# A change to a kernel

A Trainium2 kernel in Tile. Each change is traced through the code before it is run; then its result is given, and at the end why.

## The inputs

From the reference program:

~~~python
D_MODEL = 1024
BATCH = 1
SEQ = 512
DEPTH = 1
SB_HEADS = 8
SB_HEAD_DIM = 64
SB_WIDTH = SB_HEADS * SB_HEAD_DIM
Q_BLOCK = 128
CONV_WIDTH = D_MODEL // 2
CONV_K = 3
MEM_LEN = 256
MEM_HEADS = 4
MEM_HEAD_DIM = D_MODEL // MEM_HEADS
FFN_HIDDEN = -(-8 * D_MODEL // (3 * 256)) * 256
EPS = 1e-6
IN_SPLITS = (SB_WIDTH, SB_WIDTH, SB_WIDTH, CONV_WIDTH, CONV_WIDTH, CONV_WIDTH, D_MODEL, D_MODEL)
IN_WIDTH = sum(IN_SPLITS)
GRID_W = 64
CTX_LEN = 256
N_MIXERS = 2
N_MOD = 6
NORM_EPS = 1e-6
NA_HEADS = 16
NA_HEAD_DIM = D_MODEL // NA_HEADS
NA_WIN_H = 8
NA_WIN_W = 16
HY_FILTER_WIDTH = 64
HY_EMB_DIM = 33
HY_BANDS = (HY_EMB_DIM - 1) // 2
HY_SHORT_WIDTH = 3
HY_DECAY_TARGET = 1e-2
HY_SHORT_DECAY_PCT = 0.3
HY_LONG_DECAY_PCT = 1.5
D_FF = 2816
FFN_CONV_WIDTH = 3
_drawn_inputs = setup_inputs
def setup_inputs(seed=0):
    out = dict(first_inputs(seed))
    for name, value in second_inputs(seed + 1).items():
        if name != "x":
            out[name + "_2"] = value
    return out
def setup_inputs(seed=0):
    import zlib
    import numpy as np
    out = dict(_drawn_inputs(seed))
    spreads = {}
    factors = {'norm_mem_q': 8.0,
     'norm_mem_kv': 7.546,
     'l0_norm1_2': 8.0,
     'l0_na_q_gain_2': 8.0,
     'l0_na_k_gain_2': 8.0,
     'l0_na_rpb_2': 8.0,
     'l0_ffn_conv_b_2': 29.532,
     'l0_norm2_2': 7.713}
    for name, (base, spread) in spreads.items():
        noise = np.random.default_rng([zlib.crc32(name.encode()), seed]).standard_normal(out[name].shape)
        drawn = base * np.exp(spread * noise) if base else spread * noise
        out[name] = __import__('jax').numpy.asarray(drawn.astype(out[name].dtype))
    for name, factor in factors.items():
        out[name] = (out[name] * factor).astype(out[name].dtype)
    return out
~~~

## The kernel

This version passes the check below. Parts that the changes do not touch are left out, as marked.

~~~python
import contextlib
import numpy as np
import concourse.bacc as bacc
import concourse.bass as bass
import concourse.tile as tile
from concourse import mybir
from concourse.bass_utils import run_bass_kernel_spmd
F32 = mybir.dt.float32
F32R = mybir.dt.float32r
AF = mybir.ActivationFunctionType
ALU = mybir.AluOpType
AX = mybir.AxisListType
PSUM = bass.MemoryType.PSUM
D = 1024
KT = 8
T = 512
HID = 2816
NH = HID // 128
EPS = 1e-6
NEG = -1e30
VECS = [
    ("norm_mix", 8), ("norm_mem_q", 8), ("norm_mem_kv", 8), ("norm_ffn", 8), ("norm_final", 8),
    ("conv0", 4), ("conv1", 4), ("conv2", 4),
    ("norm1", 8), ("norm2", 8), ("c", 8), ("c_ctx", 8), ("b_mod", 48),
    ("qg", 1), ("kg", 1),
    ("cw0", 22), ("cw1", 22), ("cw2", 22), ("cb", 22),
]
VOFF = {}
_n = 0
for _name, _w in VECS:
    VOFF[_name] = (_n, _w)
    _n += _w
NVEC = _n
BANKS = {"lin": 3, "att": 4, "o": 1}
TAGS = {"x": 8, "mv": 16, "qk": 14, "v": 16, "A": 8, "P": 8, "pt": 6, "t": 9}
PACE = 2.29
PACE0 = 1.0
AHEAD = 3
LATE = 4
LAG = 2
STEP = 2
SB0 = 2.0
SB = 0.52
ADA_J = 2.6
ADA_M = 3.4
FILL = [("p", 1), ("p", 2), ("v", 1), ("p", 3), ("p", 4), ("v", 2), ("p", 5), ("p", 6), ("v", 3), ("p", 7)]
HIDDEN = ["qk"] * 7 + ["v"] * 4
def shape_constants():
    p = np.arange(128)
    ident = np.eye(128, dtype=np.float32)
    mean = np.full((128, 128), 1.0 / D, np.float32)
    block = np.where(p[:, None] // 64 == p[None, :] // 64, 1.0 / 64, 0.0).astype(np.float32)
    tri = np.where(p[:, None] >= p[None, :], -1.0, 0.0).astype(np.float32)
    neg = np.full((128, 128), -1.0, np.float32)
    emean = np.full((128, 128), EPS / D, np.float32)
    return np.concatenate([ident, mean, block, emean, tri, neg], axis=1)
def bias_index():
    pos = (np.arange(64) - 8) % 64
    queries = [np.arange(0, 16), np.arange(16, 32), np.arange(48, 64)]
    keys = [pos[0:32], pos[16:48], np.r_[pos[0:16], pos[48:64]]]
    blocks = []
    for qc, kc in zip(queries, keys):
        qc, kc = np.repeat(qc, 8)[:, None], np.repeat(kc, 8)[None, :]
        r = np.arange(8)
        qr, kr = np.tile(r, 16)[:, None], np.tile(r, 32)[None, :]
        start = np.clip(qc - 8, 0, 48)
        inside = (kc >= start) & (kc < start + 16)
        blocks.append(np.where(inside, (kr - qr + 7) * 31 + (kc - qc + 15), 15 * 31))
    return np.concatenate(blocks, axis=1)
def stationary(w):
    k, m = w.shape
    return w.reshape(k // 128, 128, m // 128, 128).transpose(2, 0, 1, 3)
def chunks(tiles):
    t = tiles.reshape(-1, 8, 128, 128)
    return np.ascontiguousarray(t.transpose(0, 2, 1, 3).reshape(-1, 128, 1024))
def moving(w, width, kper):
    k, m = w.shape
    t = w.reshape(k // (128 * kper), kper, 128, m // width, width).transpose(3, 0, 2, 1, 4)
    return np.ascontiguousarray(t.reshape(-1, 128, kper * width))
def feature_major(a):
    return np.ascontiguousarray(a.T.reshape(KT, 128, -1))
def layout(inp):
    g = {n: np.asarray(a) for n, a in inp.items()}
    out = {"x": feature_major(g["x"][0]), "mem": feature_major(g["mem"][0]), "ctx": feature_major(g["ctx_2"][0])}
    w_in = g["w_in"][0]
    s_in = stationary(w_in)
    out["w_qk"] = chunks(np.stack([s_in[0:4], s_in[4:8]], axis=1))
    out["w_v"] = moving(w_in[:, 1024:1536], 512, 2)
    out["w_conv"] = chunks(np.stack([s_in[12:16], s_in[20:24], s_in[16:20]], axis=1))
    out["w_gb"] = chunks(s_in[32:40])
    out["w_gate"] = chunks(np.concatenate(
        [stationary(g["w_branch_b"][0]), s_in[24:32], stationary(g["w_branch_a"][0])], axis=1))
    out["w_mix"] = chunks(stationary(g["w_mix_out"][0]))
    out["w_mem_q"] = chunks(stationary(g["w_mem_q"][0]))
    out["w_mem_k"] = chunks(stationary(g["w_mem_kv"][0][:, :1024]))
    out["w_mem_v"] = moving(g["w_mem_kv"][0][:, 1024:], 512, 2)
    out["w_mem_o"] = chunks(stationary(g["w_mem_o"][0]))
    def ffn_in(w):
        s = stationary(w)
        return chunks(np.stack([s[:NH], s[NH:]], axis=1))
    def ffn_out(w):
        s = stationary(w)
        return chunks(np.stack([s[:, :11], s[:, 11:]], axis=0))
    out["w_f1i"] = ffn_in(g["w_ffn_in"][0])
    out["w_f1o"] = ffn_out(g["w_ffn_out"][0])
    out["w_mod"] = np.ascontiguousarray(g["l0_w_mod_2"].reshape(8, 128, 6, 1024).transpose(2, 0, 1, 3))
    qkv = g["l0_na_w_qkv_2"]
    s_qkv = stationary(qkv)
    out["w_nqk"] = chunks(np.stack([s_qkv[8:16], s_qkv[0:8]], axis=1))
    out["w_nv"] = moving(qkv[:, 2048:], 256, 4)
    s_o = stationary(g["l0_na_w_o_2"])
    out["w_no"] = chunks(np.concatenate([s_o[:, :6].reshape(48, 128, 128), s_o[:, 6:].reshape(16, 128, 128)]))
    out["w_f2i"] = ffn_in(g["l0_ffn_w_up_2"])
    out["w_f2o"] = ffn_out(g["l0_ffn_w_down_2"])
    rpb = g["l0_na_rpb_2"].reshape(16, 15 * 31)
    rpb = np.concatenate([rpb, np.full((16, 1), NEG, np.float32)], axis=1)
    out["bias"] = np.ascontiguousarray(rpb[:, bias_index()])
    cw, cw2 = g["conv_w"][0], g["l0_ffn_conv_w_2"]
    vec = {
        "norm_mix": g["norm_mix"], "norm_mem_q": g["norm_mem_q"], "norm_mem_kv": g["norm_mem_kv"],
        "norm_ffn": g["norm_ffn"], "norm_final": g["norm_final"],
        "conv0": cw[0], "conv1": cw[1], "conv2": cw[2],
        "norm1": g["l0_norm1_2"], "norm2": g["l0_norm2_2"], "c": g["c_2"], "c_ctx": g["c_ctx_2"],
        "b_mod": g["l0_b_mod_2"],
        "qg": np.concatenate([g["l0_na_q_gain_2"]] * 2), "kg": np.concatenate([g["l0_na_k_gain_2"]] * 2),
        "cw0": cw2[0], "cw1": cw2[1], "cw2": cw2[2], "cb": g["l0_ffn_conv_b_2"],
    }
    out["vec"] = np.ascontiguousarray(
        np.concatenate([vec[n].reshape(w, 128).T for n, w in VECS], axis=1))
    out["const"] = shape_constants()
    return out
class Body:
    def __init__(self, tc, i, o, pools):
        self.tc, self.nc, self.i, self.o = tc, tc.nc, i, o
        self.cp, self.mp, self.wp, self.sp, self.pp, self.dp = pools
        self.turn = 0
        self.lin_tags = ["lin", "att"]
    def t(self, tag, dt=F32, cols=512):
        return self.mp.tile([128, cols], dt, tag=tag, bufs=TAGS[tag], padded_shape=[128, 512], name=tag)
    def small(self, cols):
        return self.sp.tile([128, cols], F32, tag="sm", bufs=24, padded_shape=[128, 8], name="sm")
    def bank(self, tag):
        return self.pp.tile([128, 512], F32, tag=tag, bufs=BANKS[tag], name=tag)
    def lin(self):
        self.turn += 1
        return self.bank(self.lin_tags[self.turn % len(self.lin_tags)])
    def att(self):
        return self.bank("att")
    def vec(self, name, j=0):
        a, w = VOFF[name]
        return self.V[:, a + j:a + j + 1]
    def mm(self, out, lhs, rhs, start, stop):
        return self.nc.tensor.matmul(out, lhs, rhs, start=start, stop=stop, skip_group_check=True)
    def chunk(self, src):
        nc = self.nc
        raw = self.wp.tile([128, 1024], F32, tag="raw", bufs=2, name="raw")
        nc.sync.dma_start(raw, src)
        wh = self.wp.tile([128, 1024], F32R, tag="wh", bufs=3, name="wh")
        nc.scalar.copy(wh, raw)
        wl = self.wp.tile([128, 1024], F32R, tag="wl", bufs=3, name="wl")
        nc.vector.tensor_sub(wl, raw, wh.bitcast(F32))
        return wh, wl
    def spread(self, src, tag):
        nc = self.nc
        raw = self.wp.tile([128, 1024], F32, tag="raw", bufs=2, name="raw")
        nc.sync.dma_start(raw, src)
        res = []
        for e in range(2):
            hi, lo = self.split(raw[:, e * 512:e * 512 + 512], tag)
            res += [(hi[:, s:s + 128], lo[:, s:s + 128]) for s in range(0, 512, 128)]
        return res
    def stream(self, name, ahead=False):
        src = self.i[name]
        state = {"c": -1, "w": None, "n": 0}
        if ahead:
            state["c"], state["w"] = 0, self.chunk(src[0])
        def nxt():
            c, off = divmod(state["n"], 8)
            if c != state["c"]:
                state["c"], state["w"] = c, self.chunk(src[c])
            state["n"] += 1
            s = slice(off * 128, off * 128 + 128)
            return state["w"][0][:, s], state["w"][1][:, s]
        return nxt
    def three(self, out, w, m, start, stop):
        (wh, wl), (mh, ml) = w, m
        self.mm(out, wh, mh, start, False)
        self.mm(out, wh, ml, False, False)
        self.mm(out, wl, mh, False, stop)
    def linear(self, nxt, mv, n=512):
        P = self.lin()
        for k in range(len(mv)):
            self.three(P[:, :n], nxt(), mv[k], k == 0, k == len(mv) - 1)
        return P
    def split(self, src, tag, n=512):
        nc = self.nc
        hi = self.t(tag, F32R, n)
        nc.scalar.copy(hi, src)
        lo = self.t(tag, F32R, n)
        nc.vector.tensor_sub(lo, src, hi.bitcast(F32))
        return hi, lo
    def split_scaled(self, src, col, tag, n=512):
        nc = self.nc
        hi = self.t(tag, F32R, n)
        nc.scalar.activation(hi, src, AF.Copy, scale=col)
        lo = self.t(tag, F32R, n)
        nc.vector.scalar_tensor_tensor(out=lo, in0=src, scalar=col, in1=hi.bitcast(F32),
                                       op0=ALU.mult, op1=ALU.subtract)
        return hi, lo
    def m2rstd(self, v, out, tmp, eps=EPS):
        nc = self.nc
        nc.scalar.activation(out, v, AF.Ln, bias=self.eps if eps == EPS else self.eps2)
        nc.scalar.activation(out, out, AF.Exp, scale=-0.5)
        last = nc.scalar.activation(tmp, out, AF.Square)
        nc.vector.scalar_tensor_tensor(out=tmp, in0=v, scalar=eps, in1=tmp, op0=ALU.add, op1=ALU.mult)
        nc.vector.scalar_tensor_tensor(out=out, in0=tmp, scalar=-3.0, in1=out, op0=ALU.add, op1=ALU.mult)
        return last
    def sumsq(self, tiles, n=512, cols=None):
# ... lines 219 to 231 left out
    def mean(self, acc, n=512):
        V = self.att()
        self.mm(V[:, :n], self.c_mean, acc, True, True)
        return V[:, :n]
    def rstd(self, v, n=512, tag="t", eps=EPS, last=False):
        nc = self.nc
        r = self.t(tag, F32, n)
        tmp = self.t("t", F32, n)
        norm = self.m2rstd(v, r, tmp, eps)
        nc.vector.tensor_scalar(r, r, -0.5, None, op0=ALU.mult)
        return (r, norm) if last else r
    def after(self, later, earlier):
        self.tc.add_manual_dep(later.ins, earlier.ins.name,
                               mybir.DependencyInfo(mybir.DependencyClass.NoSync, mybir.DependencyReason.DATA),
                               reason="table order")
    def tables(self):
        self.tc.keep_in_program_order(self.nc.scalar.preload_act_table_set("natural_log_exp_and_others"))
    def setup(self):
        nc, i = self.nc, self.i
        eps = self.cp.tile([128, 1], F32, name="eps")
        nc.vector.memset(eps, EPS)
        self.eps = eps
        start = self.cp.tile([128, 1], F32, name="start")
        nc.scalar.copy(start, eps)
        self.tables()
        self.V = self.cp.tile([128, NVEC], F32, name="V")
        nc.sync.dma_start(self.V, i["vec"])
        self.X = []
        for k in range(KT):
# ... lines 261 to 263 left out
            if k == 0:
                self.w_qk = self.stream("w_qk", True)
        eps2 = self.cp.tile([128, 1], F32, name="eps2")
        nc.vector.memset(eps2, EPS * EPS)
        self.eps2 = eps2
        ones = self.cp.tile([128, 1], F32, name="ones")
        nc.vector.memset(ones, 1.0)
        self.ones = ones
        g = self.cp.tile([128, 2], F32, name="g")
# ... lines 273 to 275 left out
        self.mods = self.cp.tile([128, 64], F32, name="mods")
    def constants(self):
        nc, i = self.nc, self.i
        C = self.cp.tile([128, 512], F32, name="C")
        nc.sync.dma_start(C, i["const"][:, 0:512])
        S = self.t("t", F32, 256)
        nc.sync.dma_start(S, i["const"][:, 512:768])
        self.ident, self.c_mean, self.c_block, self.c_emean = (C[:, j:j + 128] for j in range(0, 512, 128))
        R = self.cp.tile([128, 256], F32R, name="R")
        nc.scalar.copy(R, S)
        self.tri, self.neg = R[:, 0:128], R[:, 128:256]
    def adaln(self):
        nc = self.nc
        late = None
        for v in range(6):
            srcs = [(0, 0)] + ([(1, 48)] if v < 2 else [])
            for half in range(2):
                accs = [self.t("pt") for _ in srcs]
                for k in range(KT):
                    if k == LATE and late:
                        self.adaln_columns(*late)
                    w = self.t("t")
# ... lines 298 to 308 left out
    def adaln_columns(self, v, half, srcs, accs):
        nc = self.nc
        b = VOFF["b_mod"][0] + v * 8 + half * 4
        for (src, off), acc in zip(srcs, accs):
            P = self.att()
            for j in range(4):
                nc.tensor.transpose(P[:, j * 128:j * 128 + 128], acc[:, j * 128:j * 128 + 128], self.ident)
            o = off + v * 8 + half * 4
            m = self.mods[:, o:o + 4]
            nc.vector.tensor_reduce(m, P.rearrange("p (j k) -> p j k", j=4), axis=AX.X, op=ALU.add)
            nc.vector.tensor_add(m, m, self.V[:, b:b + 4])
    def mod(self, v, k, ctx=False):
        o = (48 if ctx else 0) + v * 8 + k
        return self.mods[:, o:o + 1]
# ... lines 323 to 350 left out
    def causal(self, a):
        self.nc.gpsimd.affine_select(out=a, in_=a, pattern=[[1, 128]], compare_op=ALU.is_gt, fill=0.0, base=0,
                                     channel_multiplier=-1)
    def sb_values(self, h, st, oacc):
        nc = self.nc
        z, sp = st["z"], st["sp"]
        O = self.bank("o")
        parts = []
        def apply(kb):
            v = self.SV[kb][h // 4][:, (h % 4) * 128:(h % 4) * 128 + 128]
            for n, a in enumerate(parts[kb]):
                self.mm(O[:, kb * 128:512], v, a, kb == 0 and n == 0, n == 1)
        for kb in (3, 2, 1, 0):
            for kk in range(kb, 4):
# ... lines 365 to 385 left out
    def fold(self, O, oacc, odd):
        nc = self.nc
        tmp = self.t("t")
        nc.scalar.copy(tmp[0:64], O[64:128])
        nc.vector.tensor_add(oacc[odd * 64:odd * 64 + 64], O[0:64], tmp[0:64])
    def stacks(self, hi, lo, n, tag, both):
        nc = self.nc
        res = []
        for e in range(2):
            s = slice(e * 64, e * 64 + 64)
            if both:
                a, b = self.t(tag, F32R, n), self.t(tag, F32R, n)
                for half in range(2):
                    d = slice(half * 64, half * 64 + 64)
                    nc.sync.dma_start(a[d].bitcast(F32), hi[s].bitcast(F32))
                    nc.sync.dma_start(b[d].bitcast(F32), lo[s].bitcast(F32))
                res.append((a, b))
            else:
                a = self.t(tag, F32R, n)
                nc.sync.dma_start(a[0:64].bitcast(F32), hi[s].bitcast(F32))
                nc.sync.dma_start(a[64:128].bitcast(F32), lo[s].bitcast(F32))
                res.append(a)
        return res
    def mix(self):
        nc, i = self.nc, self.i
        mv = [self.split_scaled(self.X[k], self.vec("norm_mix", k), "mv") for k in range(KT)]
        w_qk = self.w_qk
        self.lin_tags = ["lin"]
        def q_unit(dst, P=None):
            if P is None:
                P = self.linear(w_qk, mv)
            q = self.t("t")
            nc.vector.scalar_tensor_tensor(out=q, in0=P, scalar=0.125, in1=r, op0=ALU.mult, op1=ALU.mult)
            dst["q"] = self.stacks(*self.split(q, "t"), 512, "qk", True)
        def k_unit(dst, P=None):
            if P is None:
                P = self.linear(w_qk, mv)
            k = self.t("t")
            nc.vector.tensor_mul(k, P, r)
            dst["k"] = self.stacks(*self.split(k, "t"), 512, "qk", False)
        pairs = [{} for _ in range(4)]
        Pq = self.linear(w_qk, mv)
        Pk = self.linear(w_qk, mv)
        self.constants()
        wv = [self.chunk(i["w_v"][0])]
        r = self.rstd(self.mean(self.sumsq(self.X)))
        q_unit(pairs[0], Pq)
        k_unit(pairs[0], Pk)
        Pc = self.att()
        for tt in range(4):
            nc.tensor.transpose(Pc[:, tt * 128:tt * 128 + 128], r[:, tt * 128:tt * 128 + 128], self.ident)
        rc = self.small(4)
        nc.vector.tensor_copy(rc, Pc[:, 0:512:128])
        Ps = [self.bank(t) for t in ("lin", "att", "att", "att")]
        for c in range(4):
            wh, wl = wv.pop() if wv else self.chunk(i["w_v"][c])
            for kk in range(2):
                k = c * 2 + kk
                s = slice(kk * 512, kk * 512 + 512)
                for tt in range(4):
                    ts = slice(tt * 128, tt * 128 + 128)
                    self.three(Ps[tt], (mv[k][0][:, ts], mv[k][1][:, ts]), (wh[:, s], wl[:, s]), k == 0, k == 7)
        self.SV = []
        for tt in range(4):
            both = []
            for g in range(2):
                V = self.t("v", F32R)
# ... lines 453 to 463 left out
        def conv_units(j):
            P = self.linear(w_conv, mv)
# ... lines 466 to 468 left out
            P = self.linear(w_conv, mv)
# ... lines 470 to 477 left out
            P = self.linear(w_conv, mv)
# ... lines 479 to 482 left out
        def fill_units():
            for pair in range(4):
                if pair < 3:
                    q_unit(pairs[pair + 1])
                    yield
                    k_unit(pairs[pair + 1])
                    yield
                yield from conv_units(pair)
                if pair < 3:
                    yield
            for j in range(KT):
                P = self.linear(w_gb, mv)
# ... lines 495 to 501 left out
        def scores(h):
            p = pairs[h // 2]
            state[h] = {}
            return self.sb_scores(p["k"][h % 2], *p["q"][h % 2], state[h])
        for _ in scores(0):
            pass
        due = [0]
        def pace(n):
            due[0] += n
            while due[0] > 0 and next(fill, 0) is None:
                due[0] -= 1
        pace(SB0)
        for h in range(8):
            if h % 2 == 0:
                o = self.t("t")
            a = scores(h + 1) if h < 7 else iter(())
            for _ in self.sb_values(h, state.pop(h), o):
                next(a, None)
                pace(SB)
            for _ in a:
                pass
            if h % 2:
                oa.append(self.split(o, "v"))
        for _ in fill:
            pass
        self.lin_tags = ["lin", "att"]
        self.memory_norm()
        for j, m in enumerate(mb):
# ... lines 530 to 534 left out
        for j in range(KT):
            m = mb[j]
            P = self.linear(w_gate, yb)
            nc.vector.tensor_mul(m, P, m)
            P = self.linear(w_gate, mv)
# ... lines 540 to 542 left out
            P = self.linear(w_gate, oa)
# ... lines 544 to 552 left out
        for j in range(KT):
            P = self.linear(w_mix, merged)
            nc.vector.tensor_add(self.X[j], self.X[j], P)
    def memory_norm(self):
        nc, i = self.nc, self.i
        M = []
# ... lines 559 to 575 left out
    def memory(self):
# ... lines 577 to 580 left out
        K = []
        for j in range(KT):
            P = self.linear(w_k, mm, 256)[:, :256]
# ... lines 584 to 589 left out
        MV = [[None] * 2 for _ in range(2)]
        for half in range(2):
            Ps = [self.lin() for _ in range(2)]
            for c in range(4):
                wh, wl = self.chunk(i["w_mem_v"][half * 4 + c])
                for kk in range(2):
                    k = c * 2 + kk
                    s = slice(kk * 512, kk * 512 + 512)
                    for tt in range(2):
                        ts = slice(tt * 128, tt * 128 + 128)
                        self.three(Ps[tt], (mm[k][0][:, ts], mm[k][1][:, ts]), (wh[:, s], wl[:, s]), k == 0, k == 7)
            for tt in range(2):
                MV[tt][half] = self.split(Ps[tt], "v")
# ... lines 603 to 607 left out
        def query(h):
            q = []
            for d in range(2):
                P = self.linear(w_q, xq)
                t = self.t("t")
                nc.vector.scalar_tensor_tensor(out=t, in0=P, scalar=0.0625, in1=r, op0=ALU.mult, op1=ALU.mult)
                q.append(self.split(t, "qk"))
            qs_[h] = q
        def scores(h):
            q = qs_.pop(h)
            S = [self.att(), self.att()]
            for qb in range(4):
                dst = S[qb // 2][:, qb % 2 * 256:qb % 2 * 256 + 256]
                qs = slice(qb * 128, qb * 128 + 128)
                for d in range(2):
                    self.three(dst, (q[d][0][:, qs], q[d][1][:, qs]), K[h * 2 + d], d == 0, d == 1)
            Pr = []
            for b in range(2):
# ... lines 626 to 640 left out
        def values(h):
            Pr = Pr_.pop(h)
            PT = []
            for kt in range(2):
                P = self.att()
# ... lines 646 to 650 left out
            for d in range(2):
                P = self.att()
                for kt in range(2):
                    c0 = h % 2 * 256 + d * 128
                    vh, vl = MV[kt][h // 2]
                    self.three(P, (vh[:, c0:c0 + 128], vl[:, c0:c0 + 128]), PT[kt], kt == 0, kt == 1)
                os_.append(self.split(P, "A" if h < 2 else "qk"))
        self.lin_tags = ["lin"]
        query(0)
        query(1)
# ... lines 661 to 666 left out
        values(3)
        self.lin_tags = ["lin", "att"]
        w_o = self.stream("w_mem_o")
        for j in range(KT):
            P = self.linear(w_o, os_)
            nc.vector.tensor_add(self.X[j], self.X[j], P)
    def ffn1(self):
        self.tables()
        nc = self.nc
        xf = [self.split_scaled(self.X[k], self.vec("norm_ffn", k), "mv") for k in range(KT)]
        r, norm = self.rstd(self.mean(self.sumsq(self.X)), last=True)
        self.silu_c = self.cp.tile([128, 16], F32, name="silu_c")
        a, _ = VOFF["c"]
        self.after(nc.scalar.activation(self.silu_c, self.V[:, a:a + 16], AF.Silu), norm)
        w_i, w_o = self.stream("w_f1i"), self.stream("w_f1o")
        ada = self.adaln()
        due = [0.0]
        def pace(us):
            due[0] += us
            while due[0] > 0:
                due[0] -= next(ada, due[0])
        for half in range(2):
            hid = []
            for j in range(11):
                tag = HIDDEN[j]
                P = self.linear(w_i, xf)
                g = self.t("t")
                nc.vector.tensor_mul(g, P, r)
                nc.scalar.activation(g, g, AF.Silu)
                P = self.linear(w_i, xf)
                nc.vector.tensor_mul(g, g, r)
                nc.vector.tensor_mul(g, P, g)
                hid.append(self.split(g, tag))
                pace(ADA_J)
            if half:
                for _ in ada:
                    pass
                self.tables()
                acc, acc2 = self.t("pt"), self.t("pt")
            for m in range(KT):
                P = self.linear(w_o, hid)
                x = self.X[m]
                nc.vector.tensor_add(x, x, P)
                pace(ADA_M)
                if half:
                    for a, s in ((acc2, self.vec("norm_final", m)), (acc, 1.0)):
                        if m == 0:
                            nc.scalar.activation(a, x, AF.Square, scale=s)
                        else:
                            q = self.t("t")
                            nc.scalar.activation(q, x, AF.Square, scale=s)
                            nc.vector.tensor_add(a, a, q)
            if not half:
                self.context()
        self.acc, self.acc2 = acc, acc2
    def context(self):
        self.tables()
        nc, i = self.nc, self.i
        scale1 = self.cp.tile([128, 16], F32, name="scale1")
        a = VOFF["norm1"][0]
        nc.vector.scalar_tensor_tensor(out=scale1[:, 8:16], in0=self.mods[:, 56:64], scalar=1.0,
                                       in1=self.V[:, a:a + 8], op0=ALU.add, op1=ALU.mult)
        nc.vector.scalar_tensor_tensor(out=scale1[:, 0:8], in0=self.mods[:, 8:16], scalar=1.0,
                                       in1=self.V[:, a:a + 8], op0=ALU.add, op1=ALU.mult)
        b = VOFF["norm_final"][0]
        nc.vector.scalar_tensor_tensor(out=scale1[:, 0:8], in0=scale1[:, 0:8], scalar=-0.5,
                                       in1=self.V[:, b:b + 8], op0=ALU.mult, op1=ALU.mult)
        Cx = []
        for k in range(0, KT, 2):
            t = self.t("P")
            for e in range(2):
                nc.sync.dma_start(t[:, e * 256:e * 256 + 256], i["ctx"][k + e])
                Cx.append(t[:, e * 256:e * 256 + 256])
        rm = self.rstd(self.mean(self.sumsq(Cx, 256), 256), 256)
        hc = []
        for k in range(KT):
            nc.vector.scalar_tensor_tensor(out=Cx[k], in0=Cx[k], scalar=scale1[:, 8 + k:9 + k], in1=rm,
                                           op0=ALU.mult, op1=ALU.mult)
            if k % 2 == 0:
                hi2, lo2 = self.t("A", F32R), self.t("A", F32R)
            s = slice(k % 2 * 256, k % 2 * 256 + 256)
            nc.scalar.activation(hi2[:, s], Cx[k], AF.Identity, bias=self.mod(0, k, True))
            nc.vector.scalar_tensor_tensor(out=lo2[:, s], in0=Cx[k], scalar=self.mod(0, k, True),
                                           in1=hi2[:, s].bitcast(F32), op0=ALU.add, op1=ALU.subtract)
            hc.append((hi2[:, s], lo2[:, s]))
        self.hc, self.scale1 = hc, scale1
    def neighbourhood(self):
        self.tables()
        nc, i = self.nc, self.i
        hc, scale1 = self.hc, self.scale1
        def group_weights(g):
            return self.chunk(i["w_nv"][g * 2]), self.chunk(i["w_nv"][g * 2 + 1])
        w_qk = self.stream("w_nqk")
        pairs = [{} for _ in range(8)]
        groups = [{} for _ in range(4)]
        groups[0]["w"] = group_weights(0)
        pairs[0]["w"] = [w_qk() for _ in range(KT)]
        V = self.att()
        self.mm(V, self.c_mean, self.acc2, True, False)
        self.mm(V, self.c_emean, self.acc, False, True)
        r1 = self.t("t")
        self.m2rstd(V, r1, self.t("t"), EPS * EPS)
        hn = []
        scaled = {}
        for k in range(1, KT, 2):
            scaled[k] = self.t("P")
            nc.scalar.activation(scaled[k], self.X[k], AF.Copy, scale=scale1[:, k:k + 1])
        for k in range(KT):
            t = self.t("t")
            for c0, c1 in ((0, 56), (56, 64)):
                j0 = (c0 + 8) % 64
                tv = t[:, j0 * 8:(j0 + c1 - c0) * 8].rearrange("p (c r) -> p c r", r=8)
                xv, rv = (a.rearrange("p (r c) -> p c r", r=8)[:, c0:c1] for a in (scaled.get(k, self.X[k]), r1))
                if k in scaled:
                    nc.gpsimd.tensor_mul(tv, xv, rv)
                else:
                    nc.vector.scalar_tensor_tensor(out=tv, in0=xv, scalar=scale1[:, k:k + 1], in1=rv,
                                                   op0=ALU.mult, op1=ALU.mult)
            hi, lo = self.t("mv", F32R), self.t("mv", F32R)
            nc.scalar.activation(hi, t, AF.Identity, bias=self.mod(0, k))
            nc.vector.scalar_tensor_tensor(out=lo, in0=t, scalar=self.mod(0, k), in1=hi.bitcast(F32),
                                           op0=ALU.add, op1=ALU.subtract)
            hn.append((hi, lo))
        def headnorm(P, n, gcol, turn=0):
            a, b = self.t("t", F32, n), self.t("t", F32, n)
            nc.scalar.activation(a, P[:, :n], AF.Square)
            V = self.att()[:, :n]
            self.mm(V, self.c_block, a, True, True)
            self.m2rstd(V, b, a)
            for d0, d1, s0 in ((0, n - turn, turn), (n - turn, n, 0))[:2 if turn else 1]:
                nc.vector.scalar_tensor_tensor(out=a[:, d0:d1], in0=P[:, s0:s0 + d1 - d0], scalar=gcol,
                                               in1=b[:, s0:s0 + d1 - d0], op0=ALU.mult, op1=ALU.mult)
            return self.split(a, "t", n)
        def weights():
            return [w_qk() for _ in range(KT)]
        def kc_unit(p):
            P = self.lin()
            for k in range(KT):
                self.three(P[:, :256], p["w"][k], hc[k], k == 0, k == KT - 1)
                if k % STEP == STEP - 1 and k < KT - 1:
                    yield 0.36 * STEP
            hi, lo = headnorm(P, 256, self.kg)
            c2 = self.t("qk", F32R)
            p["c"] = [c2[:, 0:256], c2[:, 256:512]]
            for e in range(2):
                s = slice(e * 64, e * 64 + 64)
                nc.sync.dma_start(p["c"][e][0:64].bitcast(F32), hi[s].bitcast(F32))
                nc.sync.dma_start(p["c"][e][64:128].bitcast(F32), lo[s].bitcast(F32))
            yield 0.36 * STEP
        def k_unit(p):
            P = self.lin()
            for k in range(KT):
                self.three(P, p["w"][k], hn[k], k == 0, k == KT - 1)
                if k % STEP == STEP - 1 and k < KT - 1:
                    yield 0.72 * STEP
            p["k"] = self.stacks(*headnorm(P, 512, self.kg), 512, "qk", False)
            yield 0.72 * STEP
        def q_unit(p):
            P = self.lin()
            for k in range(KT):
                self.three(P, w_qk(), hn[k], k == 0, k == KT - 1)
                if k % STEP == STEP - 1 and k < KT - 1:
                    yield 0.72 * STEP
            p["q"] = self.stacks(*headnorm(P, 512, self.qg, 64), 512, "qk", True)
            yield 0.72 * STEP
        def v_unit(g, n):
            d = groups[g]
            if n == 0:
                if "w" not in d:
                    d["w"] = group_weights(g)
                d["v"] = []
            src, tt = (hc, n) if n < 2 else (hn, n - 2)
            P = self.lin()[:, 0:256]
            ts = slice(tt * 128, tt * 128 + 128)
            for k in range(KT):
                w = d["w"][k // 4]
                s = slice(k % 4 * 256, k % 4 * 256 + 256)
                self.three(P, (src[k][0][:, ts], src[k][1][:, ts]), (w[0][:, s], w[1][:, s]), k == 0, k == 7)
                if k % STEP == STEP - 1 and k < KT - 1:
                    yield 0.33 * STEP
            V = self.t("v", F32R)
            v4 = V.rearrange("p (h two d) -> p h two d", h=4, two=2)
            sv = P.rearrange("p (h d) -> p h d", h=4)
            nc.scalar.copy(v4[:, :, 0, :], sv)
            nc.vector.tensor_sub(v4[:, :, 1, :], sv, v4[:, :, 0, :].bitcast(F32))
            d["v"].append(V)
            yield 0.33 * STEP
        def outer(a):
            return a.rearrange("p (a s) -> p a s", s=128)[:, 0:4:3, :]
        def soft(h, st):
            p = pairs[h // 2]
            (Q1, Q2), K, KC = p["q"][h % 2], p["k"][h % 2], p["c"][h % 2]
            b01 = self.t("v")
            nc.sync.dma_start(b01, i["bias"][h, :, 0:512])
            b3 = self.t("v", F32, 256)
            nc.sync.dma_start(b3, i["bias"][h, :, 512:768])
            bias = [b01[:, 0:256], b01[:, 256:512], b01[:, 256:512], b3]
            m, nm, mc, ss = (self.small(4) for _ in range(4))
            st["P"] = []
            for b in range(4):
                A = self.att()
                keys = K[:, b * 128:b * 128 + 256] if b < 3 else outer(K)
                for dst, kv in ((A[:, 256:512], KC), (A[:, 0:256], keys)):
                    self.mm(dst, Q1[:, b * 128:b * 128 + 128], kv, True, False)
                    self.mm(dst, Q2[:, b * 128:b * 128 + 128], kv, False, True)
                mb, mcb, nmb, sb = (x[:, b:b + 1] for x in (m, mc, nm, ss))
                nc.vector.tensor_reduce(mcb, A[:, 256:512], axis=AX.X, op=ALU.max)
                nc.vector.tensor_tensor_reduce(out=A[:, 0:256], in0=A[:, 0:256], in1=bias[b], op0=ALU.add,
                                               op1=ALU.max, scale=1.0, scalar=mcb, accum_out=mb)
                nc.vector.tensor_scalar(nmb, mb, -1.0, None, op0=ALU.mult)
                P = self.t("P")
                nc.scalar.activation(P, A, AF.Exp, bias=nmb, accum_out=sb)
                nc.vector.reciprocal(sb, sb)
                nc.vector.tensor_scalar(P, P, sb, None, op0=ALU.mult)
                st["P"].append(P)
                yield
        def apply(h, st, oacc):
            P0, P1, P2, P3 = st["P"]
            V = groups[h // 4]["v"]
            def c(p, j):
                return p[:, j * 128:j * 128 + 128]
            O = self.bank("o")
            plan = [
                ([c(p, 2) for p in st["P"]], [(V[0], O, 0)]),
                ([c(p, 3) for p in st["P"]], [(V[1], O, 0)]),
                ([c(P0, 0), c(P3, 0), c(P0, 1), c(P1, 0)], [(V[2], outer(O), 0), (V[3], O[:, 0:256], 256)]),
                ([c(P1, 1), c(P2, 0), c(P2, 1), c(P3, 1)], [(V[4], O[:, 128:384], 0), (V[5], O[:, 256:512], 256)]),
            ]
            first, late = True, None
            for part in plan + [None]:
                if part:
                    P = self.att()
                    for j, a in enumerate(part[0]):
                        nc.tensor.transpose(P[:, j * 128:j * 128 + 128], a, self.ident)
                    done = (self.split(P, "pt"), part[1])
                if late:
                    pt, uses = late
                    n = 512 // len(uses)
                    for v, dst, p0 in uses:
                        v = v[:, (h % 4) * 128:(h % 4) * 128 + 128]
                        for a in pt:
                            self.mm(dst, v, a[:, p0:p0 + n], first, False)
                            first = False
                late = done
                if part:
                    yield
            self.fold(O, oacc, h % 2)
            yield
        for unit in (v_unit(0, 0), v_unit(0, 1), kc_unit(pairs[0]), v_unit(0, 2), v_unit(0, 3), v_unit(0, 4),
                     v_unit(0, 5), k_unit(pairs[0]), q_unit(pairs[0])):
            for _ in unit:
                pass
        self.lin_tags = ["lin"]
        rf = self.rstd(self.mean(self.acc))
        spill = self.dp.tile([KT, 128, 512], F32, name="spill")
        for k in range(KT):
            nc.scalar.activation(self.X[k], self.X[k], AF.Copy, scale=self.vec("norm_final", k))
            nc.gpsimd.tensor_mul(self.X[k], self.X[k], rf)
            nc.sync.dma_start(spill[k], self.X[k])
        def pair_units(pair):
            p = pairs[pair]
            p["w"] = weights()
            yield from kc_unit(p)
            yield from k_unit(p)
            yield from q_unit(p)
        def group_units(g):
            for n in range(6):
                yield from v_unit(g, n)
        w_o = self.stream("w_no")
        os_, heads = [], []
        self.X = []
        def out_units():
            while len(os_) < 6:
                if len(heads) > len(os_):
                    os_.append(self.split(heads[len(os_)], "mv"))
                else:
                    yield 0.7
            for j in range(KT):
                x = self.t("x")
                nc.sync.dma_start(x, spill[j])
                self.X.append(x)
                P = self.lin()
                for k in range(6):
                    self.three(P, w_o(), os_[k], k == 0, k == 5)
                    yield 0.65
                self.residual(P, j, slice(0, 64))
        def fill_units():
            for kind, n in FILL:
                yield from (pair_units if kind == "p" else group_units)(n)
            yield from out_units()
        fill = fill_units()
        state = {}
        due = [0.0]
        def pace(us):
            due[0] += us
            while due[0] > 0:
                cost = next(fill, None)
                if cost is None:
                    break
                due[0] -= cost
        def start(h):
            state[h] = {}
            return soft(h, state[h])
        for _ in start(0):
            pace(PACE0)
        for h in range(16):
            if h % 2 == 0:
                o = self.t("x")
            a = start(h + 1) if h < 15 else iter(())
            for _ in apply(h, state.pop(h), o):
                next(a, None)
                pace(PACE)
            for _ in a:
                pass
            if h % 2:
                heads.append(o)
        for _ in fill:
            pass
        os_ = [self.split(o, "mv") for o in heads[6:]]
        self.lin_tags = ["lin", "att"]
        w = self.spread(i["w_no"][6], "qk") + self.spread(i["w_no"][7], "qk")
        self.w_last, self.o_last = w, os_
    def residual(self, P, j, cols):
        xv = self.X[j].rearrange("p (r c) -> p c r", r=8)[:, cols]
        self.nc.vector.scalar_tensor_tensor(out=xv, in0=P.rearrange("p (c r) -> p c r", r=8), scalar=self.mod(2, j),
                                            in1=xv, op0=ALU.mult, op1=ALU.add)
    def half(self, a, h):
        return a.rearrange("p (r c) -> p r c", r=8)[:, :, h * 32:h * 32 + 32]
    def rows(self, a):
        return a.rearrange("p (r c) -> p r c", r=8)
    def ffn2(self):
        nc = self.nc
        scale2 = self.cp.tile([128, 8], F32, name="scale2")
        a = VOFF["norm2"][0]
        nc.vector.scalar_tensor_tensor(out=scale2, in0=self.mods[:, 32:40], scalar=1.0, in1=self.V[:, a:a + 8],
                                       op0=ALU.add, op1=ALU.mult)
        nc.vector.tensor_scalar(scale2, scale2, -0.5, None, op0=ALU.mult)
        hf = [(self.t("mv", F32R), self.t("mv", F32R)) for _ in range(KT)]
        w_i, w_o = self.stream("w_f2i"), self.stream("w_f2o")
        first = [([w_i() for _ in range(KT)], self.lin()) for _ in range(AHEAD)]
        def begin(n, h):
            w, P = first[n]
            for k in range(KT):
                self.three(self.half(P, h), w[k], [self.half(a, h) for a in hf[k]], k == 0, k == KT - 1)
        def project(h):
            s = slice(h * 256, h * 256 + 256)
            acc = [self.t("pt", F32, 256) for _ in range(2)]
            for n, j in enumerate(range(KT) if h == 0 else (4, 5, 6, 7, 0, 1, 2, 3)):
                P = self.lin()[:, 0:256]
                for k in range(2):
                    self.three(P, self.w_last[j * 2 + k], [o[:, s] for o in self.o_last[k]], k == 0, k == 1)
                self.residual(P, j, slice(h * 32, h * 32 + 32))
                q = acc[n] if n < 2 else self.t("t", F32, 256)
                nc.scalar.activation(self.rows(q), self.half(self.X[j], h), AF.Square)
                if n > 1:
                    (nc.gpsimd if n % 2 else nc.vector).tensor_add(acc[n % 2], acc[n % 2], q)
                yield
            V = self.att()[:, 0:256]
            for n in range(2):
                self.mm(V, self.c_mean, acc[n], n == 0, n == 1)
            norms.append(self.t("t", F32, 256))
            self.m2rstd(V, norms[h], self.t("t", F32, 256))
        def normalise(h):
            r = norms[h]
            for k in range(KT):
                t = self.t("t", F32, 256)
                tv = self.rows(t)
                if k % 2:
                    nc.scalar.activation(tv, self.half(self.X[k], h), AF.Copy, scale=scale2[:, k:k + 1])
                    nc.gpsimd.tensor_mul(t, t, r)
                else:
                    nc.vector.scalar_tensor_tensor(out=tv, in0=self.half(self.X[k], h), scalar=scale2[:, k:k + 1],
                                                   in1=self.rows(r), op0=ALU.mult, op1=ALU.mult)
                hi, lo = (self.half(a, h) for a in hf[k])
                nc.scalar.activation(hi, tv, AF.Identity, bias=self.mod(3, k))
                nc.vector.scalar_tensor_tensor(out=lo, in0=tv, scalar=self.mod(3, k), in1=hi.bitcast(F32),
                                               op0=ALU.add, op1=ALU.subtract)
                yield
        norms = []
        for _ in project(0):
            pass
        a = normalise(0)
        for _ in project(1):
            next(a)
        for _ in a:
            pass
        for n in range(AHEAD):
            begin(n, 0)
        for _ in normalise(1):
            pass
        for n in range(AHEAD):
            begin(n, 1)
        first = [P for _, P in first]
        for half in range(2):
            hid = []
            for jj in range(11):
                j = half * 11 + jj
                A, P = (first.pop(0) if first else self.linear(w_i, hf) for _ in range(2))
                g = self.t("t")
                nc.scalar.activation(g, P, AF.Identity, scale=self.vec("cw1", j), bias=self.vec("cb", j))
                nc.vector.scalar_tensor_tensor(out=g[:, 1:], in0=P[:, :511], scalar=self.vec("cw0", j),
                                               in1=g[:, 1:], op0=ALU.mult, op1=ALU.add)
                nc.vector.scalar_tensor_tensor(out=g[:, :511], in0=P[:, 1:], scalar=self.vec("cw2", j),
# ... lines 1070 to 1073 left out
            for m in range(KT):
                P = self.linear(w_o, hid)
# ... lines 1076 to 1079 left out
def body(tc, nc, i, o, stages=("mix", "memory", "ffn1", "neighbourhood", "ffn2")):
    with contextlib.ExitStack() as st:
        pools = [st.enter_context(tc.tile_pool(name=n, bufs=1)) for n in ("cp", "mp", "wp", "sp")]
        pools.append(st.enter_context(tc.tile_pool(name="pp", bufs=1, space=PSUM)))
        pools.append(st.enter_context(tc.tile_pool(name="dp", bufs=1, space=bass.MemoryType.DRAM)))
        b = Body(tc, i, o, pools)
        b.setup()
        for s in stages:
            getattr(b, s)()
        if stages[-1] != "ffn2":
            for k in range(KT):
                nc.sync.dma_start(o["y"][k], b.X[k])
def kernel(**inputs):
    arrays = layout(inputs)
    nc = bacc.Bacc("TRN2", target_bir_lowering=False, num_devices=1)
    i = {n: nc.dram_tensor(n, a.shape, mybir.dt.from_np(a.dtype), kind="ExternalInput").ap()
         for n, a in arrays.items()}
    o = {"y": nc.dram_tensor("y", (KT, 128, T), F32, kind="ExternalOutput").ap()}
    with tile.TileContext(nc) as tc:
        body(tc, nc, i, o)
    r = run_bass_kernel_spmd(nc, [arrays], core_ids=[0])
    y = np.asarray(r.results[0]["y"])
    return np.ascontiguousarray(y.reshape(D, T).T).reshape(1, T, D)
~~~

## The check

Each version is built for the chip and then run in the instruction-level simulator with its race detector on. The run must end, and the outputs must be finite and agree with the reference within bounds. A version can fail by a data race, a semaphore race, a deadlock, NaN or inf, wrong values, a read of memory that it has not written, or a refusal by the build. The simulator fills memory that was never written with NaN and refuses most reads of bytes that still belong to an earlier tile. Tile gives a tile its slot at its first write; tiles of one tag take their slots in the order in which the code first writes them, while other ready work may be reordered; a deadlock over slots is found when the kernel is built.

## Change 1, to the kernel above

~~~diff
--- before.py
+++ after.py
@@ -33,14 +33,13 @@
 NVEC = _n
 BANKS = {"lin": 3, "att": 4, "o": 1}
 TAGS = {"x": 8, "mv": 16, "qk": 14, "v": 16, "A": 8, "P": 8, "pt": 6, "t": 9}
-PACE = 2.29
-PACE0 = 1.0
+PACE = 2.2
+PACE0 = 2.0
 AHEAD = 3
 LATE = 4
 LAG = 2
-STEP = 2
-SB0 = 2.0
-SB = 0.52
+SB0 = 2.3
+SB = 0.5
 ADA_J = 2.6
 ADA_M = 3.4
 FILL = [("p", 1), ("p", 2), ("v", 1), ("p", 3), ("p", 4), ("v", 2), ("p", 5), ("p", 6), ("v", 3), ("p", 7)]
@@ -803,8 +802,6 @@
             P = self.lin()
             for k in range(KT):
                 self.three(P[:, :256], p["w"][k], hc[k], k == 0, k == KT - 1)
-                if k % STEP == STEP - 1 and k < KT - 1:
-                    yield 0.36 * STEP
             hi, lo = headnorm(P, 256, self.kg)
             c2 = self.t("qk", F32R)
             p["c"] = [c2[:, 0:256], c2[:, 256:512]]
@@ -812,23 +809,14 @@
                 s = slice(e * 64, e * 64 + 64)
                 nc.sync.dma_start(p["c"][e][0:64].bitcast(F32), hi[s].bitcast(F32))
                 nc.sync.dma_start(p["c"][e][64:128].bitcast(F32), lo[s].bitcast(F32))
-            yield 0.36 * STEP
         def k_unit(p):
             P = self.lin()
             for k in range(KT):
                 self.three(P, p["w"][k], hn[k], k == 0, k == KT - 1)
-                if k % STEP == STEP - 1 and k < KT - 1:
-                    yield 0.72 * STEP
             p["k"] = self.stacks(*headnorm(P, 512, self.kg), 512, "qk", False)
-            yield 0.72 * STEP
         def q_unit(p):
-            P = self.lin()
-            for k in range(KT):
-                self.three(P, w_qk(), hn[k], k == 0, k == KT - 1)
-                if k % STEP == STEP - 1 and k < KT - 1:
-                    yield 0.72 * STEP
+            P = self.linear(w_qk, hn)
             p["q"] = self.stacks(*headnorm(P, 512, self.qg, 64), 512, "qk", True)
-            yield 0.72 * STEP
         def v_unit(g, n):
             d = groups[g]
             if n == 0:
@@ -842,15 +830,12 @@
                 w = d["w"][k // 4]
                 s = slice(k % 4 * 256, k % 4 * 256 + 256)
                 self.three(P, (src[k][0][:, ts], src[k][1][:, ts]), (w[0][:, s], w[1][:, s]), k == 0, k == 7)
-                if k % STEP == STEP - 1 and k < KT - 1:
-                    yield 0.33 * STEP
             V = self.t("v", F32R)
             v4 = V.rearrange("p (h two d) -> p h two d", h=4, two=2)
             sv = P.rearrange("p (h d) -> p h d", h=4)
             nc.scalar.copy(v4[:, :, 0, :], sv)
             nc.vector.tensor_sub(v4[:, :, 1, :], sv, v4[:, :, 0, :].bitcast(F32))
             d["v"].append(V)
-            yield 0.33 * STEP
         def outer(a):
             return a.rearrange("p (a s) -> p a s", s=128)[:, 0:4:3, :]
         def soft(h, st):
@@ -912,10 +897,13 @@
                     yield
             self.fold(O, oacc, h % 2)
             yield
-        for unit in (v_unit(0, 0), v_unit(0, 1), kc_unit(pairs[0]), v_unit(0, 2), v_unit(0, 3), v_unit(0, 4),
-                     v_unit(0, 5), k_unit(pairs[0]), q_unit(pairs[0])):
-            for _ in unit:
-                pass
+        v_unit(0, 0)
+        v_unit(0, 1)
+        kc_unit(pairs[0])
+        for n in range(2, 6):
+            v_unit(0, n)
+        k_unit(pairs[0])
+        q_unit(pairs[0])
         self.lin_tags = ["lin"]
         rf = self.rstd(self.mean(self.acc))
         spill = self.dp.tile([KT, 128, 512], F32, name="spill")
@@ -926,12 +914,16 @@
         def pair_units(pair):
             p = pairs[pair]
             p["w"] = weights()
-            yield from kc_unit(p)
-            yield from k_unit(p)
-            yield from q_unit(p)
+            kc_unit(p)
+            yield 3.0
+            k_unit(p)
+            yield 6.0
+            q_unit(p)
+            yield 6.0
         def group_units(g):
             for n in range(6):
-                yield from v_unit(g, n)
+                v_unit(g, n)
+                yield 2.6
         w_o = self.stream("w_no")
         os_, heads = [], []
         self.X = []
~~~

### Trace

1. Diff by hunk.
 - Constants: `PACE` 2.29→2.2, `PACE0` 1.0→2.0, `SB0` 2.0→2.3, `SB` 0.52→0.5; `STEP` is deleted.
 - `kc_unit`, `k_unit`, `q_unit`: every yield goes. `q_unit` calls `self.linear(w_qk, hn)`. Tags lin, att, t, qk; weights wh/wl.
 - `v_unit`: both yields go. Tags lin, v; weights wh/wl.
 - First units: plain calls replace the draining loop.
 - `pair_units` yields 3.0, 6.0, 6.0; `group_units` yields 2.6 six times.

2. Does any unit remain a generator, so that a plain call would emit nothing? `kc_unit` loses 2 yields, `k_unit` 2, `q_unit` 2, `v_unit` 2 (`0.33 * STEP` in the loop and at the end). None is left in those bodies, so calls run at once. `pair_units` and `group_units` still yield, so `yield from (pair_units if ...)(n)` works. All printed uses of `STEP` are gone.

3. Does `self.linear(w_qk, hn)` equal the old loop? It takes `self.lin()` first, then `nxt()` and `three` for 8 k with start at k==0 and stop at k==7, on `P[:, :512]`. Same bank choice, same weight tiles, same flags. Initial order is still v0, v1, kc, v2..v5, k, q, so the `lin_tags` rotation and the chunk order (two group chunks, one k chunk, then the q chunk in the slot freed by a group chunk) match the code before.

4. Cumulative fill costs. A pair is 15, with kc at +0, k at +3, q at +9; a group is 15.6, last unit at +13. Starts: p1 0, p2 15, v1 30, p3 45.6, p4 60.6, v2 75.6, p5 91.2, p6 106.2, v3 121.2, p7 136.8, out 151.8. A unit runs once the budget B exceeds its start. `start(0)` gives 4 paces of 2.0, B=8. `apply` yields 4 times plus once after `fold`, so each head adds 5·2.2=11; before head h, B=8+11h.

5. Is a pair emitted before `soft` reads `p["q"]`? `soft(2p)` first runs at h=2p-1, with B=22p-3. The q starts against B are: p1 9/19, p2 24/41, p3 54.6/63, p4 69.6/85, p5 100.2/107, p6 115.2/129, p7 145.8/151. The closest is p7, by 5.2. No KeyError and no missing tile.

6. Is a group ready before `apply(4g)` indexes `V[5]`? B=8+44g: g1 43/52, g2 88.6/96, g3 134.2/140. All precede.

7. Does the fill run too far ahead of the 14 qk slots? A pair takes 1 (c2) + 2 (k) + 4 (q) = 7, so two pairs fill the tag. Pair p's c and k (3 tiles) fit in the k and two q tiles freed by `soft(2p-4)`. Its q tiles need `soft(2p-3)`, fully emitted at B=22p-25. That gives p2 24 against 19, p3 54.6/41, p4 69.6/63, p5 100.2/85, p6 115.2/107, p7 145.8/129. The c starts against 22p-36: p2 15/8, p4 60.6/52, p6 106.2/96, the rest wider. Every needed reader already stands earlier in the code. No cycle over qk.

8. Tag v, 16 slots: groups 0 and 1 take 12 and two heads' biases take 4. Group 2 wants group 0's slots, last read in `apply(3)`, emitted by B=52; it starts at 75.6. Group 3 starts at 121.2, `apply(7)` ends at 96. Both order correctly.

9. Output phase, tags x and mv. At 151.8 (h=13, first pace, B=153.2) heads h=1,3,..,11 are complete, so `heads` holds 6 and all six splits are emitted: 12 mv tiles, after p7's q has read hn for the last time. Each j then costs 6·0.65=3.9. Before `fold` of h=14, B=170.8, so j=0..4 have been issued: 5 x tiles plus o6, and o7 is the seventh. It finds a slot. The old pacing gave 4+14·11.45+4·2.29=173.46 against 148.32, or 7 x tiles there, so pressure on o7 falls.

10. Could the remaining x tiles still deadlock? Eight X tiles plus o6 and o7 make 10 for 8 slots; x6 waits for o6 to be released. o6's reader is `self.split(o, "mv")`, later in the code, needing mv slots 13 and 14. Those were freed by hn and do not queue behind tag x, so that split can go first. P for j=6 and j=7 hold 2 of 3 lin banks meanwhile, and the split needs none. `apply(15)` uses att and o, which the wait does not hold. This closes.

11. PSUM: units formerly left a lin accumulation open across soft and apply steps; now each closes before other code is emitted. No bank is written by two open groups, and tags lin, att, o have 3+4+1=8 banks, unchanged. The Trainium skill's PSUM page says that a second first-matmul in the same bank and quadrants clears the other group's bits; the one place with interleaved regions is `soft`'s A, which runs one group to stop before the next, unchanged. `O` takes only one `first`, also unchanged.

12. Tag t, 9 slots: `headnorm` takes a, b, hi, lo, and `stacks` reads hi and lo by DMA into qk. With qk slots available by step 7, those DMAs need no later code, so t frees and `fold`'s tmp follows. Weights: the stream order p, q, group is untouched; at most q's chunk plus two group chunks, 3 of 3, are live.

13. Mix pacing. `pace(2.3)` emits 3 units, where 2.0 emitted 2: q and k of pair 1, then the first conv unit. Later the sixth unit needs B>5: yield 6 both before (5.12) and after (5.3). The eleventh, B>10, falls at yield 16 in both cases (10.32, 10.3). Units move by about one yield. `conv_units`, `sb_scores` and parts of `sb_values` are left out, so their exact tile counts and the yields per head cannot be formed. Pair 1 is complete before head 1 in any case.

14. Could the early conv unit trap a slot? The code before emitted that same unit at the first yield of head 0, so only its place relative to one slice of `sb_values` and one of `scores(1)` moves. Nothing printed shows a tile it holds that this slice needs. A small residual doubt stays with the left-out lines.

15. Weighing. The riskiest new accesses are pair 7's q tiles being ready for `soft(14)`, closed by 145.8 < 151, and pair 2's q slots against `soft(1)`, closed by 24 > 19. Values cannot change, since every unit computes the same products. No fault was found; the forecast is a pass, with doubt mainly in the unseen mix lines.

Verdict before the run: it passes the check (chance of passing: 90 in 100).

### Result

The version passed the check.

## Why change 1 passed

A near version deadlocked:

~~~text
DeadlockException: Deadlock detected!
Tile x_11281 (needed by I-11451, InstTensorTensor from kernel.py::390) is waiting for a slot of tag 'x' (without tag= or offset=, a tile's tag is its name) of pool 'mp' (bufs=8); all of that tag's slots are held by x_10975, x_11051, x_11086, x_11167, x_11237, x_11272, x_11354, x_11430.
Tile wh_12000 (needed by I-12001, InstTensorCopy from kernel.py::159) is waiting for a slot of tag 'wh' (without tag= or offset=, a tile's tag is its name) of pool 'wp' (bufs=3); all of that tag's slots are held by wh_11560, wh_11567, wh_11574.
[cut]
~~~

From that version to this one (the hunks that bear on the fault; one other is left out):

~~~diff
--- before.py
+++ after.py
@@ -34,12 +34,11 @@
 BANKS = {"lin": 3, "att": 4, "o": 1}
 TAGS = {"x": 8, "mv": 16, "qk": 14, "v": 16, "A": 8, "P": 8, "pt": 6, "t": 9}
-PACE = 2.35
-PACE0 = 1.0
+PACE = 2.2
+PACE0 = 2.0
 AHEAD = 3
 LATE = 4
 LAG = 2
-STEP = 4
-SB0 = 2.0
-SB = 0.52
+SB0 = 2.3
+SB = 0.5
 ADA_J = 2.6
 ADA_M = 3.4
@@ -804,6 +803,4 @@
             for k in range(KT):
                 self.three(P[:, :256], p["w"][k], hc[k], k == 0, k == KT - 1)
-                if k % STEP == STEP - 1 and k < KT - 1:
-                    yield 0.36 * STEP
             hi, lo = headnorm(P, 256, self.kg)
             c2 = self.t("qk", F32R)
@@ -813,21 +810,12 @@
                 nc.sync.dma_start(p["c"][e][0:64].bitcast(F32), hi[s].bitcast(F32))
                 nc.sync.dma_start(p["c"][e][64:128].bitcast(F32), lo[s].bitcast(F32))
-            yield 0.36 * STEP
         def k_unit(p):
             P = self.lin()
             for k in range(KT):
                 self.three(P, p["w"][k], hn[k], k == 0, k == KT - 1)
-                if k % STEP == STEP - 1 and k < KT - 1:
-                    yield 0.72 * STEP
             p["k"] = self.stacks(*headnorm(P, 512, self.kg), 512, "qk", False)
-            yield 0.72 * STEP
         def q_unit(p):
-            P = self.lin()
-            for k in range(KT):
-                self.three(P, w_qk(), hn[k], k == 0, k == KT - 1)
-                if k % STEP == STEP - 1 and k < KT - 1:
-                    yield 0.72 * STEP
+            P = self.linear(w_qk, hn)
             p["q"] = self.stacks(*headnorm(P, 512, self.qg, 64), 512, "qk", True)
-            yield 0.72 * STEP
         def v_unit(g, n):
             d = groups[g]
@@ -843,6 +831,4 @@
                 s = slice(k % 4 * 256, k % 4 * 256 + 256)
                 self.three(P, (src[k][0][:, ts], src[k][1][:, ts]), (w[0][:, s], w[1][:, s]), k == 0, k == 7)
-                if k % STEP == STEP - 1 and k < KT - 1:
-                    yield 0.33 * STEP
             V = self.t("v", F32R)
             v4 = V.rearrange("p (h two d) -> p h two d", h=4, two=2)
@@ -851,5 +837,4 @@
             nc.vector.tensor_sub(v4[:, :, 1, :], sv, v4[:, :, 0, :].bitcast(F32))
             d["v"].append(V)
-            yield 0.33 * STEP
         def outer(a):
             return a.rearrange("p (a s) -> p a s", s=128)[:, 0:4:3, :]
@@ -927,10 +915,14 @@
             p = pairs[pair]
             p["w"] = weights()
-            yield from kc_unit(p)
-            yield from k_unit(p)
-            yield from q_unit(p)
+            kc_unit(p)
+            yield 3.0
+            k_unit(p)
+            yield 6.0
+            q_unit(p)
+            yield 6.0
         def group_units(g):
             for n in range(6):
-                yield from v_unit(g, n)
+                v_unit(g, n)
+                yield 2.6
         w_o = self.stream("w_no")
         os_, heads = [], []
~~~

The tightest place is tag "x" in `neighbourhood`. `o = self.t("x")` gets its slot only at its first write in `fold`, while `out_units` writes `x = self.t("x")` from `spill`. Those eight tiles live on as `self.X`.

In the near version, fill costs before `out_units` total 7·14.4 + 3·15.84 = 148.32. Before `fold` for h=14 the budget is 4 + 14·11.75 + 4·2.35 = 177.9. Residual tile j=7 starts at 175.62, so all eight precede the last `o`. Once `o6` is split they take every slot, and none is freed until `ffn2`, which needs that `o`.

The message agrees. `x_11281` waits in an `InstTensorTensor`, likely `fold`'s add. Six holders are numbered below it and two above, and the budget gives six residual tiles before h=14 and two more before the fold. The `wh_12000` wait is likely downstream.

Here `PACE = 2.2` with `PACE0 = 2.0` gives 170.8, and the new yields start the output at 151.8. Only j=0..4 precede that fold, so `o7` is seventh. Later, x6 takes `o6`'s slot and x7 takes `o7`'s; both releases are splits that need no x slot. The rule is the check's: slots go at first write, in code order within a tag.

On a chip. No chip run of this version is shown, and a pass in the simulator leaves that open.

The trace in hindsight. Steps 9 and 10 decided it: five residual tiles before the last `o`, against seven in the earlier passing kernel, both recounted correctly. Step 12 is false in "at most q's chunk plus two group chunks": in the opening the k chunk stands beside the two group chunks; the total is still 3. Step 10 is incomplete: it names only x6 waiting for `o6`. x7 starts at 179.1, before `fold` for h=15 at 181.8, and waits for `o7`, whose release needs no x slot. Step 15 ranks pair 7 and pair 2 as riskiest, while the near run broke on tag x. Step 11 is too broad: `out_units` still yields 0.65 inside its k loop with its lin group open, and `scores` in `memory` and `begin` in `ffn2` also put two regions in one bank, each group stopped before the next starts; its conclusion that no bank has two open groups stands for the printed code. Steps 13 and 14 rested partly on left-out lines; the pass settles their doubt for the simulator.

To carry over. When a change alters pacing budgets or yield costs in code that interleaves two writers of one tag, count how many long-lived tiles are first written before the short-lived tile whose consumer must run before they are released. Compare that count with the tag's `bufs`.
